# A change to a kernel

A Trainium2 kernel in raw Bass. Each change is traced through the code before it is run; then its result is given, and at the end why.

## The inputs

From the reference program:

~~~python
D_MODEL = 1024
BATCH = 1
SEQ = 256
DEPTH = 2
CHUNK = 64
Q_BLOCK = 128
LN_EPS = 1e-5
SB_HEADS = 8
SB_HEAD_DIM = 64
SB_WIDTH = SB_HEADS * SB_HEAD_DIM
RET_HEADS = 4
RET_HEAD_DIM = 128
RET_WIDTH = RET_HEADS * RET_HEAD_DIM
EVEN_IN = 3 * SB_WIDTH + 4 * RET_WIDTH
EVEN_MIX = SB_WIDTH + RET_WIDTH
DIFF_HEADS = 8
DIFF_HEAD_DIM = 64
DIFF_V_DIM = 2 * DIFF_HEAD_DIM
DIFF_QK = DIFF_HEADS * 2 * DIFF_HEAD_DIM
DIFF_VW = DIFF_HEADS * DIFF_V_DIM
ODD_IN = 2 * DIFF_QK + DIFF_VW
N_GROUPS = 4
EXPERTS_PER_GROUP = 8
N_EXPERTS = N_GROUPS * EXPERTS_PER_GROUP
TOP_K = 2
EXPERT_FF = 512
MOE_BLOCK = 128
N_EVEN = (DEPTH + 1) // 2
N_ODD = DEPTH // 2
GRID_W = 64
CTX_LEN = 256
N_MIXERS = 4
EPS = 1e-6
ROPE_THETA = 10000.0
NEG_INF = -1e30
HEAD_DIM = 64
D_FF = -(-(8 * D_MODEL) // (3 * 256)) * 256
SWA_HEADS = D_MODEL // HEAD_DIM
SWA_KV_HEADS = 4
SWA_WINDOW = 128
NA_HEADS = D_MODEL // HEAD_DIM
NA_KH = 8
NA_KW = 16
NA_QCB = 16
NA_SLAB = 2 * NA_KW
MLA_HEADS = 16
MLA_NOPE = 64
def setup_inputs(seed=0):
    out = dict(first_inputs(seed))
    for name, value in second_inputs(seed + 1).items():
        if name != "x":
            out[name + "_2"] = value
    return out
def setup_inputs(seed=0):
    import zlib
    import numpy as np
    out = dict(_drawn_inputs(seed))
    spreads = {}
    factors = {'b_ada': 2.813,
     'ret_gn_g': 8.0,
     'lambda_q1': 3.441,
     'lambda_k1': 5.108,
     'lambda_q2': 3.379,
     'lambda_k2': 4.735,
     'diff_subln_g': 8.0,
     'moe_b_group': 8.0,
     'moe_b_router': 5.877,
     'b_ada_2': 4.385,
     'g_mix_2': 8.0,
     'g_ffn_2': 2.67,
     'swa_g_q_2': 8.0,
     'swa_g_k_2': 8.0,
     'swa_sink_2': 8.0,
     'na_g_q_2': 8.0,
     'na_g_k_2': 8.0,
     'na_rpb_2': 8.0}
    for name, (base, spread) in spreads.items():
        noise = np.random.default_rng([zlib.crc32(name.encode()), seed]).standard_normal(out[name].shape)
        drawn = base * np.exp(spread * noise) if base else spread * noise
        out[name] = __import__('jax').numpy.asarray(drawn.astype(out[name].dtype))
    for name, factor in factors.items():
        out[name] = (out[name] * factor).astype(out[name].dtype)
    return out
~~~

## The kernel

This version passes the check below. Parts that the changes do not touch are left out, as marked.

~~~python
from contextlib import ExitStack
import numpy as np
import concourse.bass as bass
from concourse import mybir
F32 = mybir.dt.float32
I32 = mybir.dt.int32
ALU = mybir.AluOpType
ACT = mybir.ActivationFunctionType
AX_X = mybir.AxisListType.X
P = 128
D = 1024
KT = D // P
S = 256
# ... lines 14 to 20 left out
D_FF = 2816
FFT = D_FF // P
HQ, HKV = 16, 4
# ... lines 24 to 28 left out
RING = 12
SLOT = 2048
# ... lines 31 to 37 left out
PASSES = tuple(len(v) for v in PASS_RANKS)
# ... lines 39 to 54 left out
CONST = {}
# ... lines 56 to 63 left out
CONST_W = _at
X_BANKS, CTX_BANKS, ALL_BANKS = (0, 1, 2, 3, 4), (5, 6, 7), tuple(range(8))
# ... lines 66 to 75 stand in the diff
    steps += [("nrm", 0), ("nrm", 1), ("swap", 0)] + [("nrm", j) for j in range(2, 5)]
    steps += [("head", n) for n in range(HQ + 5)]
    steps += [("out", i) for i in range(8)] + [("sq", 1), ("rms", 1)]
    for c in range(CHUNKS):
        n = range(4 * c, min(4 * c + 4, FFT))
# ... lines 81 to 86 left out
COLS = {}
# ... lines 88 to 95 left out
def shape_constants():
# ... lines 97 to 149 left out
    half = 16
# ... lines 151 to 160 left out
def build(nc, a, out):
    ctx = ExitStack()
    with ctx:
        def sb(name, shape, dt=F32):
            return ctx.enter_context(nc.sbuf_tensor(name, shape, dt))
        def sem(name):
            return ctx.enter_context(nc.semaphore(name))
        ring = sb("ring", [P, RING, SLOT])
# ... lines 169 to 174 left out
        mod = sb("mod", [P, 4, 48, 2])
# ... lines 176 to 185 left out
        bank = [ctx.enter_context(nc.psum_tensor(f"bank{i}", [P, 512], F32)) for i in range(8)]
        def K(name):
            lo, hi = CONST[name]
            return const[:, lo:hi]
        def C(name, i=0, n=None):
            lo, hi = COLS[name]
# ... lines 192 to 194 left out
        after = first[:, 1920:2048]
# ... lines 196 to 200 left out
        def W(lo, *dims):
            n = int(np.prod(dims))
            v = work[:, lo:lo + n]
            if len(dims) == 1:
                return v
            names = "abcd"[:len(dims)]
            return v.rearrange(f"p ({' '.join(names)}) -> p {' '.join(names)}", **dict(zip(names, dims)))
        def X(lo, *dims):
            n = int(np.prod(dims))
            v = scratch[:, lo:lo + n]
            if len(dims) == 1:
                return v
            names = "abcd"[:len(dims)]
            return v.rearrange(f"p ({' '.join(names)}) -> p {' '.join(names)}", **dict(zip(names, dims)))
# ... lines 215 to 254 left out
        nq = W(0, 8, S)
# ... lines 256 to 261 stand in the diff
        hc = res[:, 1]
        uc = X(2048, KT, S)
        cq = u[:, 1]
        ck, cks, cv = ckv[:, 0:2], ckv[:, 2:4], ckv[:, 4:6]
        cz = [X(0, 512), X(512, 512), W(11520, 512), cq[:, 0:2].rearrange("p a s -> p (a s)")]
# ... lines 267 to 282 left out
        tile0, slot0 = {}, {}
        loads = []
        state = {"t": 0, "n": 0, "x": ALL_BANKS, "at": 0, "ctx": 0}
        per_pos = [0] * RING
        bank_of, nth, ahead = [], [], []
        last_in, used = [None] * 8, [0] * 8
        def new_tile(b):
            t = state["t"]
            bank_of.append(b)
            ahead.append(last_in[b])
            used[b] += 1
            nth.append(used[b])
            last_in[b] = t
            state["t"] += 1
            return t
        def x_banks(banks):
            state["x"], state["at"] = banks, 0
        def new_load(src, rel):
            r = state["n"] % RING
            per_pos[r] += 1
            loads.append((r, per_pos[r], src, rel))
            state["n"] += 1
        def job(name, tiles, sources=(), release=None):
            tile0[name] = state["t"]
            slot0[name] = len(loads)
            for _ in range(tiles):
                new_tile(state["x"][state["at"] % len(state["x"])])
                state["at"] += 1
            for i, src in enumerate(sources):
                by_tile = release is None or i == len(sources) - 1
                new_load(src, ("tile", state["t"] - 1) if by_tile else ("down", release + i + 1))
        def panel(w, g):
            return [w[g, half].rearrange("p (k n) -> p k n", n=512) for half in range(2)]
        ada_nth = {}
        def ada_jobs(L, g0, g1):
            w = a["w_ada"][L] if L < 2 else a["w_ada_2"][L - 2]
# ... lines 319 to 325 stand in the diff
                dot_nth[L, i] = len(dot_nth) + 1
                dot_at[L, i] = len(loads)
                new_load(w[i if L < 2 else i - 8].rearrange("p (k n) -> p k n", n=D), ("dots", dot_nth[L, i]))
# ... lines 329 to 332 left out
        def context_sources(kind, i):
# ... lines 334 to 341 left out
            if kind in ("gate", "up"):
                return pair("ctx_gate_up", (i + FFT * (kind == "up")) // 2)
# ... lines 344 to 350 stand in the diff
            if kind == "v3":
# ... lines 352 to 362 left out
        def ctx_jobs(*point):
            n = ctx_plan(*point)
            points[point], todo[:n] = todo[:n], []
            for kind, i in points[point]:
                if kind == "head":
                    if i < HQ:
                        ctx_tile("S", i)
# ... lines 370 to 372 left out
                        ctx_tile("T", i - 3)
                elif kind != "sq":
                    ctx_tile(kind, i)
                key, src = context_sources(kind, i)
# ... lines 377 to 381 left out
        def expert_jobs(l):
            moe_banks.append([last_in[b] for b in X_BANKS])
            for i, ranks in enumerate(PASS_RANKS[l]):
                ctx_jobs(l, i, "g")
                for ph in range(6):
                    phase_at[l, i, ph] = len(loads)
                    for rank in ranks:
                        new_load((l, rank, ph), ("phase", 6 * i + ph + 1))
                    ctx_jobs(l, i, ph)
                    if ph == 3:
                        ctx_jobs(l, i, "t")
# ... lines 393 to 402 stand in the diff
        job("adafin0a", 1)
        job("even.0", 4, panel(a["even_w_in"][0], 0))
        dot_jobs(0, 8, 12)
        job("even.1", 4, panel(a["even_w_in"][0], 1))
        dot_jobs(0, 12, 16)
# ... lines 408 to 486 left out
        for L in (2, 3):
# ... lines 488 to 513 left out
                if n >= 5 and n % 2:
                    job(f"aO{L}.{(n - 5) // 2}", 1)
# ... lines 516 to 525 stand in the diff
        NB = {2: 0, 3: 10}
        RMS_N = {2: (5, 6), 3: (7, 8)}
        U_N = {2: (8, 16), 3: (24, 32)}
# ... lines 529 to 531 left out
        def NT(L, i):
            if L == 2:
                return tile2["nrm", i]
            if i < 8:
                return tile0[f"in3.{2 + i // 4}"] + 2 * (i % 4) + 1
            return tile0[f"in3.{4 + (i - 8) // 4}"] + (1, 2, 4, 5)[i % 4]
        def IT(g, i):
# ... lines 539 to 547 stand in the diff
        moved = [sem(f"bank{i}_moved") for i in range(8)]
        loaded = [sem(f"slot{i}_loaded") for i in range(RING)]
        mloaded = [[sem(f"moe{l}_slot{i}_loaded") for i in range(RING)] for l in range(2)]
        down_used = sem("down_slot_used")
# ... lines 552 to 562 left out
        u_act, u_dve = sem("u_by_act"), sem("u_by_dve")
# ... lines 564 to 569 left out
        soft_z, soft_e, soft_p = sem("scores_shifted"), sem("exponentials_ready"), sem("probabilities_ready")
# ... lines 571 to 580 left out
        for l in range(2):
            moe.append({n: sem(f"moe{l}_{n}") for n in (
                "selected", "gathered", "xg_by_act", "xg_by_dve", "phase", "silu", "hidden", "turned", "turned_out",
                "y_by_act", "y_by_dve", "spread_ready", "scattered", "summed", "step")})
        chain_v, chain_a = sem("dve_step"), sem("act_step")
        chain_adac = sem("modulation_sums_turned")
        res_ready = sem("residual_complete")
# ... lines 588 to 593 stand in the diff
            "head_squares", "head_normed", "second_key_squares", "second_key_normed"))
        c_z, c_e, c_p = sem("ctx_maxima"), sem("ctx_exponentials"), sem("ctx_probabilities")
        def is_filled(eng, t):
            eng.wait_ge(filled[bank_of[t]], nth[t])
        def is_moved(eng, t):
            eng.wait_ge(moved[bank_of[t]], nth[t])
        def T(name, i=0):
            return tile0[name] + i
        def B(t):
            return bank[bank_of[t]]
        block = ctx.enter_context(nc.Block())
        @block.sync
        def _(sp):
            def expert_load(l, e, ph, r, landed):
                at = slice(e, e + 1) if isinstance(e, int) else bass.ds(e - 1, 1)
                if ph < 4:
                    w = a["moe_w1"] if ph < 2 else a["moe_w3"]
                    src = w[l, at, ph % 2].rearrange("a p (k n) -> p (a k) n", n=512)
                else:
                    src = a["moe_w2"][l, at, ph - 4].rearrange("a p (k n) -> p (a k) n", n=D)
                dst = ring[:, r, :].rearrange("p (k n) -> p k n", n=src.shape[2])
                sp.dma_start(dst, src).then_inc(landed, 16)
            def expert_id(at):
                return sp.value_load(info[0:1, at], min_val=1, max_val=N_EXPERTS)
            def left_over(l):
                m = moe[l]
                sp.wait_ge(info_done, 2 * l + 2)
                more = sp.value_load(info[0:1, 0:1], min_val=1, max_val=MAX_GROUPS)
                with sp.Fori(0, more) as i:
                    e = [expert_id(bass.ds(1 + RANKED + GRP * i + j, 1)) for j in range(GRP)]
                    for ph in range(6):
                        freed, first = 6 * PASSES[l] + ph - 2, 1
# ... lines 626 to 641 left out
            for n, (r, count, src, _) in enumerate(loads):
# ... lines 643 to 645 left out
                if behind:
                    l = behind[0]
                    sp.wait_ge(moe[l]["phase"], more * 6 + (6 * PASSES[l] - 2 + (n - moe_end[l]) // GRP))
                elif n >= RING:
# ... lines 650 to 654 left out
                    elif kind == "dots":
                        sp.wait_ge(dots_done, v)
                    elif kind == "phase":
                        sp.wait_ge(moe[loads[n - RING][2][0]]["phase"], v)
                    else:
                        sp.wait_ge(down_used, v)
                if isinstance(src, tuple):
                    l, rank, ph = src
                    if n == phase_at[l, 1 if l == 0 else 0, 0]:
                        sp.wait_ge(info_done, 2 * l + 1)
                    if l == 0 and rank < GRP:
                        held[rank] = FIXED[rank]
                    elif ph == 0:
                        held[rank] = expert_id(slice(1 + rank, 2 + rank))
                    expert_load(l, held[rank], ph, r, loaded[r])
# ... lines 670 to 677 stand in the diff
        def _(pe):
            def open_tile(t):
                if ahead[t] is not None:
                    is_moved(pe, ahead[t])
                return B(t)
            def mm(o, l, r, start=True, stop=True):
                return pe.matmul(o, l, r, start=start, stop=stop, skip_group_check=True)
            def slot(n):
                r, count, src, _ = loads[n]
                pe.wait_ge(loaded[r], 16 * count)
                return ring[:, r, :].rearrange("p (k n) -> p k n", n=src.shape[2])
            def panel_slots(name):
                n = slot0[name]
                s0, s1 = slot(n), slot(n + 1)
                return lambda k: (s0, s1)[k // 4][:, k % 4]
            def ada(L, g0, g1):
                pe.wait_ge(condrep_done, 1)
                for g in range(g0, g1):
# ... lines 696 to 701 left out
                    r.then_inc(filled[bank_of[t]], 1)
            def ada_sums(L, part):
# ... lines 704 to 707 left out
                lo = CONST["quad"][0]
# ... lines 709 to 712 left out
            def project(name, rhs, width, tiles=4, first_tile=0, w=None):
                w = w or panel_slots(name)
                for i in range(tiles):
                    t = T(name, first_tile + i)
                    b = open_tile(t)
                    for k in range(KT):
                        r = mm(b[:, 0:width], w(k)[:, P * i:P * i + P], rhs(k), start=k == 0, stop=k == KT - 1)
                    r.then_inc(filled[bank_of[t]], 1)
# ... lines 721 to 758 left out
                def rhs(k):
                    if k not in seen:
                        if k < U_DVE:
                            pe.wait_ge(u_dve, U_DVE * n + k + 1)
                        else:
                            pe.wait_ge(u_act, (KT - U_DVE) * n + k - U_DVE + 1)
                        seen.add(k)
                    return u[:, 0, k]
# ... lines 767 to 818 left out
                            one_tile(ctile["S", i], lambda o: [
                                (o[:, S * b:S * b + S], cq[at, i // 2, P * b:P * b + P], keys) for b in range(2)])
                        if i % 2 and i >= 5:
                            pair = (i - 5) // 2
                            is_moved(pe, ctile["T", 2 * pair])
                            is_moved(pe, ctile["T", 2 * pair + 1])
# ... lines 825 to 831 left out
                            t = ctile["T", v]
# ... lines 833 to 851 left out
                            is_moved(pe, ctile["up", 4 * c + f])
# ... lines 853 to 1069 left out
            def experts(l):
# ... lines 1071 to 1122 left out
                for i, ranks in enumerate(PASS_RANKS[l]):
                    experts = len(ranks)
                    def ranked(ph, j):
                        r, count = loads[phase_at[l, i, ph] + j][0:2]
# ... lines 1127 to 1141 left out
            def u_in(base):
                seen = set()
                def rhs(k):
                    if k not in seen:
                        pe.wait_ge(u_act, base + k + 1)
                        seen.add(k)
                    return u[:, 0, k]
                return rhs
# ... lines 1150 to 1152 left out
            def rotate(i):
                pe.wait_ge(nrm_q, i + 1)
                src = wq[:, i] if i < 8 else kx[:, i - 8]
                one_tile(RT(i), lambda o: [(o[:, 0:S], K("rot"), src)])
            def attention(L):
                for n in range(HQ + 4):
                    if n < HQ:
# ... lines 1160 to 1162 left out
                        for far in range(2):
                            for d in range(2):
                                at = slice(64 * d, 64 * d + 64)
                                kv = n // 2 // 2
                                if L == 2:
                                    q = wq[at, n // 2]
                                    own, kept = (kx, ck) if kv % 2 == d else (kxs, cks)
# ... lines 1170 to 1174 left out
                                if far:
                                    r.then_inc(filled[bank_of[tiles[d]]], 1)
                    if 2 <= n < HQ + 2:
                        v = n - 2
                        for d in range(2):
                            t = T(f"aT{L}.{v}", d)
                            z = zbuf[L][(2 * v + d) % 6]
                            pe.wait_ge(soft_p, SB0[L] + 2 * v + d + 1)
# ... lines 1183 to 1185 left out
                            r.then_inc(filled[bank_of[t]], 1)
# ... lines 1187 to 1201 left out
                                calls.append((o[64 * j:64 * j + 64, 0:S], val, pT[:, v % 4, kb], kb == 0, kb == 3))
                        one_tile(t, lambda o: calls)
# ... lines 1204 to 1227 stand in the diff
                    ctx("rms2a")
                ru = u_in(U_N[L][0])
# ... lines 1230 to 1294 left out
        def _(act):
            def f(o, i, func, **kw):
                return act.activation(o, i, func, **kw)
# ... lines 1298 to 1323 left out
            def copy_tile(t, o, width, func=ACT.Copy, **kw):
                is_filled(act, t)
                f(o, B(t)[:, 0:width], func, **kw).then_inc(moved[bank_of[t]], 1)
# ... lines 1327 to 1335 left out
                                is_moved(act, ctile["down", 4 * (CHUNKS - 1) + k // 2])
# ... lines 1337 to 1371 left out
                            t = ctile["S", i]
                            if i >= 4:
                                is_filled(act, ctile["T", i - 4])
# ... lines 1375 to 1385 left out
                            copy_tile(ctile["T", v], cpT[:, v % 2].rearrange("p a s -> p (a s)"), 512)
                    elif kind == "gate":
                        if i % 4 == 0 and i:
                            is_filled(act, ctile["down", i - 1])
# ... lines 1390 to 1473 left out
            def experts(l):
# ... lines 1475 to 1487 left out
                def one_pass(i, ctx):
# ... lines 1489 to 1495 left out
                    f(sil, bank[2][:, :], ACT.Silu).then_inc(m["silu"], 1)
# ... lines 1497 to 1500 left out
                    f(hidT.rearrange("p a b -> p (a b)"), bank[4][:, :], ACT.Copy).then_inc(m["turned_out"], 1)
# ... lines 1502 to 1504 left out
                    f(ysb[:, 0:512], bank[4][:, :], ACT.Copy).then_inc(m["y_by_act"], 1)
# ... lines 1506 to 1516 left out
            def rms(L, half, name):
                if half == 0 and L == 2:
                    act.wait_ge(x_act, 4 * KT)
                sqv = W(0, KT, S)
                for k in range(KT):
# ... lines 1522 to 1528 stand in the diff
                for k in range(KT):
                    cnt["cent"] += 1
                    act.wait_ge(cent_done, cnt["cent"])
                    f(u[:, 0, k], u[:, 0, k], ACT.Identity, bias=mod[:, L, 24 * half + k, 0:1]).then_inc(u_act, 1)
            def head_norms(L):
                def square(i):
                    if L == 3 and i < 8:
                        src = nq[:, i]
                        is_moved(act, T(f"in3.{i // 4}", i % 4))
                    elif L == 3:
                        src = nk[:, i - 8]
                        is_moved(act, IT(i // 4, i % 4))
                    else:
                        src = wq[:, i] if i < 8 else kx[:, i - 8]
# ... lines 1543 to 1545 left out
                    f(nsq(i), src, ACT.Square).then_inc(nsq_done, 1)
# ... lines 1547 to 1566 left out
            def attention(L):
                def exps(q):
                    h, qb = SEQ[q]
                    tS = T(f"aS{L}.{q // 2}", q % 2)
                    act.wait_ge(soft_z, SB0[L] + q + 1)
                    sm = tiny[:, 16 + 16 * (q % 4):32 + 16 * (q % 4)]
                    z = zbuf[L][q % 6]
                    f(z[:, S:2 * S], B(tS)[:, S:2 * S], ACT.Exp, bias=sm[:, 4:5],
                      accum_out=sm[:, 6:7]).then_inc(moved[bank_of[tS]], 1)
# ... lines 1576 to 1583 left out
                for n in range(HQ + 2):
                    for qb in range(2):
                        if n < HQ:
                            exps(2 * n + qb)
# ... lines 1588 to 1593 stand in the diff
                    ctx("rms2a")
                    head_norms(2)
                    copy_tile(T("kswap"), kxs.rearrange("p a s -> p (a s)"), 512)
                    spread(2)
                else:
                    for i in range(8):
                        copy_tile(T(f"in3.{i // 4}", i % 4), nq[:, i], S)
# ... lines 1601 to 1608 stand in the diff
            f(cond[:, :], cols[:, 0:24], ACT.Silu).then_inc(cond_done, 1)
            spread(0)
            act.wait_ge(loaded[loads[3][0]], 16)
            act.dma_start(const[:, 2 * P:CONST_W], a["const"][:, 2 * P:CONST_W]).then_inc(const_in, 16)
            act.wait_ge(loaded[loads[5][0]], 16)
# ... lines 1614 to 1623 left out
        def _(dve):
# ... lines 1625 to 1629 left out
            tt, ts, stt = dve.tensor_tensor, dve.tensor_scalar, dve.scalar_tensor_tensor
            def ada(L, g0, g1):
                for g in range(g0, g1):
# ... lines 1633 to 1636 left out
                    dve.transpose(adaT[:, :], B(t)[:, :]).then_inc(moved[bank_of[t]], 1)
# ... lines 1638 to 1656 left out
            def spread_ready(n):
                for i in range(2):
                    is_moved(dve, T(f"spread{n}", i))
            def dots(L, s0, s1):
                n = {0: 0, 1: 0 if s0 < 8 else 1, 3: 2}[L]
                for i in range(s0, s1):
                    r, count, _, _ = loads[dot_at[L, i]]
                    dve.wait_ge(loaded[r], 16 * count)
                    for c in range(2):
                        w = ring[:, r, D * c:D * c + D]
                        v = dve.tensor_tensor_reduce(out=w, in0=w, in1=spread_in[n], scale=1.0,
                                                     scalar=C("b_ada", 48 * L + 2 * i + c, 1), op0=ALU.mult, op1=ALU.add,
                                                     accum_out=mod[:, L, 2 * i + c, 0:1])
                    v.then_inc(dots_done, 1)
            def dots_ready(L, part):
                dve.wait_ge(dots_done, dot_nth[L, 7 if part == "a" else 23])
                scales(L, part)
# ... lines 1674 to 1692 left out
            def copy_tile(t, o, width):
                is_filled(dve, t)
                dve.tensor_copy(o, B(t)[:, 0:width]).then_inc(moved[bank_of[t]], 1)
# ... lines 1696 to 1723 left out
                            t = ctile["S", i]
# ... lines 1725 to 1745 left out
                                is_moved(dve, ctile["down", i - 4])
# ... lines 1747 to 2096 left out
            def experts(l):
# ... lines 2098 to 2114 left out
                def one_pass(i, ctx):
# ... lines 2116 to 2133 left out
                    tt(hid, sil, bank[3][:, :], ALU.mult).then_inc(m["hidden"], 1)
# ... lines 2135 to 2152 left out
                for k in range(KT):
                    stt(x[:, k], acc[:, k], mod[:, l, 40 + k, 0:1], x[:, k], ALU.mult, ALU.add).then_inc(res_ready, 1)
# ... lines 2155 to 2157 left out
            def rms(L, half, name):
                if half == 1:
                    for k in range(KT):
                        is_moved(dve, T(f"out{L}.{k // 4}", k % 4))
# ... lines 2162 to 2169 stand in the diff
                        ALU.mult).then_inc(cent_done, 1)
                cnt["cent"] += KT
            def add_second(L, names, gate):
                for k, t in enumerate(names):
                    is_filled(dve, t)
                    stt(x[:, k], B(t)[:, 0:S], mod[:, L, gate + k, 0:1], x[:, k], ALU.mult,
                        ALU.add).then_inc(moved[bank_of[t]], 1)
            def head_norms(L):
                def rotate(i):
# ... lines 2179 to 2182 left out
                    tt(w, B(t)[:, 0:S], rope[:, 256:512], ALU.mult).then_inc(moved[bank_of[t]], 1)
                    step(tt(v, v, rope[:, 0:256], ALU.mult))
                    tt(v, v, w, ALU.add).then_inc(nrm_done, 1)
                if L == 2:
                    dve.wait_ge(rope_in, 16)
                    for kind, i in steps2:
                        if kind == "nrm":
# ... lines 2190 to 2193 left out
                            stt(v, v, g, r, ALU.mult, ALU.mult).then_inc(nrm_q, 1)
# ... lines 2195 to 2209 left out
            def attention(L):
                def scalars(n):
                    return tiny[:, 16 + 32 * (n % 2):48 + 32 * (n % 2)].rearrange("p (d c) -> p d c", d=2)
                def shift(n):
# ... lines 2214 to 2239 left out
                    ts(sm[:, :, 4], sm[:, :, 1], -1.0, None, ALU.mult).then_inc(soft_z, 2)
                def norm(n):
                    sm = scalars(n)
                    dve.wait_ge(soft_e, SB0[L] + 2 * n + 2)
# ... lines 2244 to 2248 left out
                for n in range(HQ + 5):
# ... lines 2250 to 2252 left out
                        norm(n - 1)
# ... lines 2254 to 2279 stand in the diff
            experts(1)
# ... lines 2281 to 2283 left out
        def _(pool):
# ... lines 2285 to 2296 left out
            pool.dma_start(dist, a["first"][:, 1536:1920]).then_inc(dist_in, 16)
# ... lines 2298 to 2304 stand in the diff
                    pool.wait_ge(soft_z, SB0[3] + 4 * ((h - 4) // 2) + 3 + h % 2)
                for b in range(2):
                    src = bass.AP(rpb.tensor, h * 465 + (5 - b) * 31 + 15, [[HQ * 465 - 1, 64], [31, 6], [1, 64]])
                    pool.dma_start(btab[64 * b:64 * b + 64, h % 4], src).then_inc(bias_in[h % 4], 16)
# ... lines 2309 to 2311 left out
def lay_out(inputs):
# ... lines 2313 to 2320 left out
    def slots(v, n):
        lead, (rows_, width) = v.shape[:-2], v.shape[-2:]
        per = SLOT // n
        v = v.reshape(-1, rows_ // (per * P), per, P, width // n, n).transpose(0, 4, 1, 3, 2, 5)
        groups = (width // n,) if width > n else ()
        return np.ascontiguousarray(v).reshape(*lead, *groups, rows_ // (per * P), P, SLOT)
    def twice(v):
        return np.concatenate([v.reshape(-1, 1)] * 2)
    parts = [col(g["c"]), col(g["c_2"]), col(g["c_ctx_2"]), col(g["ln1_g"]), col(g["ln1_b"]), col(g["ln2_g"]),
# ... lines 2330 to 2336 left out
    arrays = {"cols": np.ascontiguousarray(np.concatenate(parts, 1)), "const": const, "first": first, "rope": rope}
    for name, key in (("x", "x"), ("ctx", "ctx_2")):
        arrays[name] = np.ascontiguousarray(g[key][0].T.reshape(KT, P, S).transpose(1, 0, 2))
    for name in _INS:
        arrays[name] = np.ascontiguousarray(g[name])
# ... lines 2342 to 2346 left out
    gu = g["w_gate_up_2"].reshape(2, D, 2, FFT, P)
    order = sorted(((gate_up(n, up), up, n) for n in range(FFT) for up in (0, 1)))
    g["w_gate_up_2"] = np.stack([gu[:, :, up, n] for _, up, n in order], 2).reshape(2, D, 2 * D_FF)
    def rows_of(w):
        n = w.shape[-1] // (2 * P)
        w = np.swapaxes(w, -1, -2).reshape(*w.shape[:-2], n, 2, P, D)
        return np.ascontiguousarray(np.swapaxes(w, -3, -2)).reshape(*w.shape[:-3], P, 2 * D)
    arrays["w_ada_t"] = rows_of(g["w_ada"])
    arrays["w_ada_2_t"] = rows_of(g["w_ada_2"][1, :, 2 * D:6 * D])
# ... lines 2356 to 2361 stand in the diff
    return arrays
def kernel(**inputs):
# ... lines 2364 to 2366 left out
    arrays = {f"in_{k}": v for k, v in lay_out(inputs).items()}
# ... lines 2368 to 2374 left out
~~~

## The check

Each version is built for the chip and then run in the instruction-level simulator with its race detector on. The run must end, and the outputs must be finite and agree with the reference within bounds. A version can fail by a data race, a semaphore race, a deadlock, NaN or inf, wrong values, a read of memory that it has not written, or a refusal by the build. The simulator fills memory that was never written with NaN and refuses most reads of bytes that still belong to an earlier tile.

## Change 1, to the kernel above

~~~diff
--- before.py
+++ after.py
@@ -66,10 +66,10 @@
 CHUNKS = -(-FFT // 4)
 U_DVE = 6
 NORM_PAIRS = (4, 0, 1, 2, 3)
+GU_PANELS = FFT // 2
+W_TILES = ("p1", "p6", "p5", "p3", "p2", "p7", "p4")
 def gate_up(n, up):
-    if n < FFT // 4 * 4:
-        return 2 * (n // 4) + up, n % 4
-    return 2 * (FFT // 4), n % 4 + 2 * up
+    return n // 2, n % 2 + 2 * up
 def context_steps():
     steps = [("sq", 0), ("rms", 0)]
     steps += [("q", i) for i in range(8)] + [("k", 0), ("k", 1), ("v", 0), ("v", 1)]
@@ -256,6 +256,14 @@
         nk = W(2048, 8, S)
         nv = W(4096, 2, D)
         hidden = W(0, FFT, S)
+        wsum = [W(5632 + 3072 * (1 - p), 3, 4, 2 * P) for p in range(2)]
+        dsum = [W(5632 + 1536 * p, 3, 512) for p in range(2)]
+        usum = X(256, 3, 4, P)
+        kept = [X(1792 + 768 * p, 3, 2, P) for p in range(2)]
+        hsum = [X(3328 + 384 * p, 3, P) for p in range(2)]
+        parts = X(0, 2, 4, P)
+        first_product, third_part = W(8704, 512), W(5632 + 3072 - 512, 512)
+        total = X(1024, KT, S)
         pT = X(0, 4, 4, S)
         zbuf = {2: [W(4096 + 512 * i, 512) for i in range(6)], 3: [W(6144 + 512 * i, 512) for i in range(6)]}
         btab = W(9216, 4, 6, GRID_W)
@@ -319,7 +327,7 @@
             for g in range(g0, g1):
                 ada_nth[L, g] = len(ada_nth)
                 job(f"ada{L}.{g}", 1, panel(w, g))
-        dot_at, dot_nth = {}, {}
+        dot_at, dot_nth, down_at = {}, {}, {}
         def dot_jobs(L, s0, s1):
             w = a["w_ada_t"][L] if L < 2 else a["w_ada_2_t"]
             for i in range(s0, s1):
@@ -344,7 +352,7 @@
             if kind == "down":
                 c, j = i // 4, i % 4
                 if 4 * c + 4 > FFT:
-                    return ("ctx_down", c, 0), a["w_down_2"][0, 2 * c].rearrange("p (k n) -> p k n", n=D)
+                    return ("ctx_down", c, 0), a["ctx_down_end"][0].rearrange("p (k n) -> p k n", n=D)
                 return ("ctx_down", c, j // 2), a["ctx_down"][j // 2, c].rearrange("p (k n) -> p k n", n=512)
             if kind == "k3":
                 return pair("ctx_kv3", i // 2)
@@ -393,10 +401,25 @@
                 ctx_jobs(l, i, "s")
             moe_end.append(len(loads))
             assert all(v[3][0] in ("phase", "context") for v in loads[-RING:]) and MAX_GROUPS <= 8
+        def winograd_jobs(name, g, sources):
+            x0, y0, z0 = (0, 1, 2) if g % 2 == 0 else (3, 4, 5)
+            tile0[name] = state["t"]
+            slot0[name] = len(loads)
+            for b in (x0, x0, x0, x0, y0, z0, z0):
+                new_tile(b)
+            for src in sources:
+                new_load(src, ("tile", state["t"] - 1))
         def down_jobs(L):
             v = a["w_down_2"]
-            job(f"down{L}", 8, [v[L - 2, i].rearrange("p (k n) -> p k n", n=D) for i in range(FFT // 2)],
-                release=(L - 2) * (FFT // 2 - 1))
+            tile0[f"down{L}"] = state["t"]
+            for b in (6, 4, 5, 1, 7, 3, 2):
+                new_tile(b)
+            for i in range(FFT // 2):
+                down_at[L, i] = len(loads)
+                new_load(v[L - 2, i].rearrange("p (k n) -> p k n", n=D), ("down", (L - 2) * (FFT // 2 - 1) + i + 1) if i < FFT // 2 - 1
+                         else ("tile", state["t"] - 1))
+                if L == 2 and 1 <= i < 7:
+                    dot_jobs(3, 17 + i, 18 + i)
         job("spread0", 2)
         ada_jobs(0, 0, 2)
         dot_jobs(0, 4, 8)
@@ -516,10 +539,10 @@
             for g in range(2):
                 job(f"out{L}.{g}", 4, panel(w_o, g))
             job(f"rms{L}b", 1)
-            for g in range(11):
-                job(f"gu{L}.{g}", 4, panel(a["w_gate_up_2"][L - 2], g))
-                if L == 2 and g < 8:
-                    dot_jobs(3, 8 + 2 * g, 10 + 2 * g)
+            for g in range(GU_PANELS):
+                winograd_jobs(f"gu{L}.{g}", g, panel(a["w_gate_up_2"][L - 2], g))
+                if L == 2 and g < 10:
+                    dot_jobs(3, 8 + g, 9 + g)
             down_jobs(L)
         SEQ = [(2 * (n // 2) + d, n % 2) for n in range(HQ) for d in range(2)]
         SB0 = {2: DIFF_HEADS, 3: DIFF_HEADS + len(SEQ)}
@@ -539,9 +562,13 @@
             return tile0[f"in3.{g}"] + (i if g < 2 else 2 * i if g < 4 else 3 * i)
         def RT(i):
             return tile2["rot", i]
-        def GU(L, n, up=False):
-            g, i = gate_up(n, up)
-            return tile0[f"gu{L}.{g}"] + i
+        def PT(name, product):
+            return tile0[name] + W_TILES.index(product)
+        W_SUMS = {"s1": 1, "s3": 2, "s2": 3, "s4": 4}
+        T_SUMS = {"t1": 1, "t3": 2, "t2": 3, "t4": 4}
+        SUMS_AT = {2: 0, 3: 8 * GU_PANELS}
+        TOKENS_AT = {2: 0, 3: 4 + 4 * GU_PANELS}
+        HIDDEN_AT = {2: 0, 3: 2 * GU_PANELS}
         def nsq(i, width=S):
             return X(1024 + 512 * (i % 2), width)
         filled = [sem(f"bank{i}_filled") for i in range(8)]
@@ -588,6 +615,8 @@
         nsq_done = sem("head_squares_ready")
         wroute_in = sem("router_weights_loaded")
         out_done = sem("output_stored")
+        wsum_done, tsum_done = sem("weight_sums_ready"), sem("token_sums_ready")
+        gate_done, hidden_done, x_done = sem("gate_ready"), sem("hidden_ready"), sem("residual_by_ffn")
         dist_in, x_in = sem("distances_loaded"), sem("input_loaded")
         c_sq, c_cent, c_u = sem("ctx_squares"), sem("ctx_scaled"), sem("ctx_modulated")
         c_nsq, c_nrm, c_nsq3, c_nrm3 = (sem(f"ctx_{n}") for n in (
@@ -670,8 +699,7 @@
                 else:
                     dst = ring[:, r, :].rearrange("p (k n) -> p k n", n=src.shape[2])
                     sp.dma_start(dst, src).then_inc(loaded[r], 16)
-            for i in range(8):
-                is_moved(sp, T("down3", i))
+            sp.wait_ge(x_done, 2 * KT)
             sp.dma_start(out, x).then_inc(out_done, 16)
             sp.wait_ge(out_done, 16)
         @block.tensor
@@ -1204,24 +1232,87 @@
                 for pair in range(HQ // 2):
                     is_moved(pe, T(f"aO{L}.{pair}"))
             def ffn(L):
-                rhs = u_in(U_N[L][1])
-                for g in range(11):
-                    project(f"gu{L}.{g}", rhs, S)
-                for i in range(8):
-                    open_tile(T(f"down{L}", i))
-                for n in range(FFT):
-                    is_moved(pe, GU(L, n, True))
+                ru = u_in(U_N[L][1])
+                lo, hi = slice(0, P), slice(P, S)
+                def sums_ready(at, n):
+                    pe.wait_ge(wsum_done, SUMS_AT[L] + 4 * at + W_SUMS[n])
+                def tokens_ready(at, n):
+                    pe.wait_ge(tsum_done, TOKENS_AT[L] + 4 * at + T_SUMS[n])
+                def product(g, name, w, rhs):
+                    t = PT(f"gu{L}.{g}", name)
+                    o = open_tile(t)
+                    fresh = name in ("p1", "p2", "p7")
+                    for m in range(2):
+                        for k in range(4):
+                            r = mm(o[:, P * m:P * m + P], w(k)[:, P * m:P * m + P], rhs(k), fresh and m + k == 0, k == 3)
+                    r.then_inc(filled[bank_of[t]], 1)
+                def half(g, i):
+                    s = slot(slot0[f"gu{L}.{g}"] + i)
+                    return lambda k, c: s[:, k, 2 * P * c:2 * P * c + 2 * P]
+                def early(g):
+                    w = half(g, 0)
+                    product(g, "p1", lambda k: w(k, 0), lambda k: ru(k)[:, lo])
+                def p2(g):
+                    w = half(g, 1)
+                    product(g, "p2", lambda k: w(k, 0), lambda k: ru(4 + k)[:, lo])
+                def p7(g):
+                    sums_ready(g, "s3")
+                    tokens_ready(0, "t3")
+                    w = half(g, 0)
+                    product(g, "p7", lambda k: w(k, 1), lambda k: u[:, 0, k, hi])
+                def p6(g):
+                    sums_ready(g, "s2")
+                    tokens_ready(0, "t2")
+                    product(g, "p6", lambda k: wsum[g % 2][:, 1, k], lambda k: usum[:, 1, k])
+                def p5(g):
+                    product(g, "p5", lambda k: wsum[g % 2][:, 0, k], lambda k: usum[:, 0, k])
+                def p3(g):
+                    sums_ready(g, "s4")
+                    product(g, "p3", lambda k: wsum[g % 2][:, 2, k], lambda k: u[:, 0, 4 + k, hi])
+                def p4(g):
+                    tokens_ready(0, "t4")
+                    w = half(g, 1)
+                    product(g, "p4", lambda k: w(k, 1), lambda k: usum[:, 2, k])
+                for g in range(GU_PANELS + 1):
+                    if g < GU_PANELS:
+                        early(g)
+                    if g:
+                        p5(g - 1)
+                    if g < GU_PANELS:
+                        p2(g)
+                    if g:
+                        p3(g - 1)
+                    if g < GU_PANELS:
+                        p7(g)
+                    if g:
+                        p4(g - 1)
+                    if g < GU_PANELS:
+                        p6(g)
                 for i in range(FFT // 2):
-                    w = slot(slot0[f"down{L}"] + i)
-                    for k in range(2):
-                        f = 2 * i + k
-                        for c in range(8):
-                            t = T(f"down{L}", c)
-                            r = mm(B(t)[:, 0:S], w[:, k, P * c:P * c + P], hidden[:, f], f == 0, f == FFT - 1)
-                            if f == FFT - 1:
-                                r.then_inc(filled[bank_of[t]], 1)
-                            elif k == 1 and c == 7:
-                                r.then_inc(down_used, 1)
+                    w = slot(down_at[L, i])
+                    pe.wait_ge(hidden_done, HIDDEN_AT[L] + 2 * ((i + FFT // 2) // 2 + 1))
+                    h, h2, d, e = hidden[:, i], hidden[:, i + FFT // 2], dsum[i % 2], hsum[i % 2]
+                    def part(name, lhs, rhs):
+                        t = PT(f"down{L}", name)
+                        o = B(t) if i else open_tile(t)
+                        for m in range(4):
+                            r = mm(o[:, P * m:P * m + P], lhs[:, P * m:P * m + P], rhs, i + m == 0, i == FFT // 2 - 1)
+                        if i == FFT // 2 - 1:
+                            r.then_inc(filled[bank_of[t]], 1)
+                        return r
+                    part("p1", w[:, 0, 0:512], h[:, lo])
+                    part("p2", w[:, 1, 0:512], h2[:, lo])
+                    sums_ready(GU_PANELS + i, "s2")
+                    tokens_ready(1 + i, "t2")
+                    part("p6", d[:, 1], e[:, 1])
+                    part("p5", d[:, 0], e[:, 0])
+                    sums_ready(GU_PANELS + i, "s4")
+                    part("p3", d[:, 2], h2[:, hi])
+                    part("p7", w[:, 0, 512:1024], h[:, hi])
+                    tokens_ready(1 + i, "t4")
+                    r = part("p4", w[:, 1, 512:1024], e[:, 2])
+                    if i < FFT // 2 - 1:
+                        r.then_inc(down_used, 1)
             def second(L):
                 rms_sums(f"rms{L}a", RMS_N[L][0])
                 if L == 2:
@@ -1522,7 +1613,7 @@
                     if half == 1:
                         is_moved(act, T(f"out{L}.{k // 4}", k % 4))
                     elif L == 3:
-                        is_moved(act, T("down2", k))
+                        act.wait_ge(x_done, k + 1)
                     f(sqv[:, k], x[:, k], ACT.Square).then_inc(sq_act, 1)
                 deviation(T(name), X(0, S), S, D, "eps_rms")
                 act.wait_ge(mod_done, MOD_N[L, half])
@@ -1588,6 +1679,35 @@
                     for qb in range(2):
                         if n >= 2:
                             turned(2 * (n - 2) + qb)
+            def ffn(L):
+                def pair_of(t):
+                    return B(t)[:, 0:S].rearrange("p (a n) -> p a n", a=2)
+                def keep(g, name, i):
+                    t = PT(f"gu{L}.{g}", name)
+                    is_filled(act, t)
+                    f(kept[g % 2][:, i], pair_of(t), ACT.Copy).then_inc(moved[bank_of[t]], 1)
+                for g in range(GU_PANELS + 1):
+                    if g >= 2:
+                        act.wait_ge(hidden_done, HIDDEN_AT[L] + 2 * (g - 2) + 1)
+                    if g < GU_PANELS:
+                        if g >= 2:
+                            is_moved(act, PT(f"gu{L}.{g - 2}", "p2"))
+                        keep(g, "p1", 0)
+                    if g:
+                        keep(g - 1, "p5", 2)
+                        t = PT(f"gu{L}.{g - 1}", "p3")
+                        is_filled(act, t)
+                        f(hidden[:, 2 * g - 2:2 * g, P:S], pair_of(t), ACT.Silu).then_inc(moved[bank_of[t]], 1)
+                    if g < GU_PANELS:
+                        is_moved(act, PT(f"gu{L}.{g}", "p2"))
+                        v = hidden[:, 2 * g:2 * g + 2, 0:P]
+                        f(v, v, ACT.Silu).then_inc(gate_done, 1)
+                        if g >= 2:
+                            act.wait_ge(hidden_done, HIDDEN_AT[L] + 2 * (g - 2) + 2)
+                        keep(g, "p6", 1)
+                t = PT(f"down{L}", "p1")
+                is_filled(act, t)
+                f(first_product, B(t)[:, :], ACT.Copy).then_inc(moved[bank_of[t]], 1)
             def second(L):
                 rms(L, 0, f"rms{L}a")
                 if L == 2:
@@ -1601,8 +1721,7 @@
                     head_norms(3)
                 attention(L)
                 rms(L, 1, f"rms{L}b")
-                for n in range(FFT):
-                    copy_tile(GU(L, n), hidden[:, n], S, ACT.Silu)
+                ffn(L)
             act.dma_start(cols[:, :], a["cols"]).then_inc(cols_in, 16)
             act.dma_start(const[:, 0:2 * P], a["const"][:, 0:2 * P]).then_inc(ident_in, 16)
             act.wait_ge(cols_in, 16)
@@ -2162,8 +2281,7 @@
                 elif L == 2:
                     dve.wait_ge(x_act, 4 * KT)
                 else:
-                    for k in range(KT):
-                        is_moved(dve, T("down2", k))
+                    dve.wait_ge(x_done, KT)
                 invert(T(name), X(0, S))
                 for k in range(KT):
                     stt(u[:, 0, k], x[:, k], mod[:, L, 24 * half + 8 + k, 0:1], X(0, S), ALU.mult,
@@ -2254,26 +2372,141 @@
                     if n >= 6 and n % 2 == 0:
                         pair = (n - 6) // 2
                         copy_tile(T(f"aO{L}.{pair}"), u[:, 0, pair], S)
+            def slot_loaded(n):
+                r, count, src, _ = loads[n]
+                dve.wait_ge(loaded[r], 16 * count)
+                return ring[:, r, :].rearrange("p (k n) -> p k n", n=src.shape[2])
+            def weight_sums(L, g, names):
+                s0, s1 = (slot_loaded(slot0[f"gu{L}.{g}"] + i) for i in range(2))
+                a11, a12, a21, a22 = s0[:, :, 0:2 * P], s1[:, :, 0:2 * P], s0[:, :, 2 * P:], s1[:, :, 2 * P:]
+                block_sums(L, g, names, a11, a12, a21, a22, wsum[g % 2])
+            def block_sums(L, at, names, a11, a12, a21, a22, to):
+                base = SUMS_AT[L] + 4 * at
+                for n in names:
+                    if n == "s1":
+                        r = tt(to[:, 0], a21, a22, ALU.add)
+                    elif n == "s3":
+                        dve.wait_ge(wsum_done, base + W_SUMS["s1"])
+                        r = tt(a21, a11, a21, ALU.subtract)
+                    elif n == "s2":
+                        dve.wait_ge(wsum_done, base + W_SUMS["s1"])
+                        r = tt(to[:, 1], to[:, 0], a11, ALU.subtract)
+                    else:
+                        dve.wait_ge(wsum_done, base + W_SUMS["s2"])
+                        r = tt(to[:, 2], a12, to[:, 1], ALU.subtract)
+                    r.then_inc(wsum_done, 1)
+            def token_sums(L, at, b11, b12, b21, b22, to, halves=None):
+                base = TOKENS_AT[L] + 4 * at
+                if halves:
+                    halves(0)
+                tt(to[:, 0], b12, b11, ALU.subtract).then_inc(tsum_done, 1)
+                if halves:
+                    halves(1)
+                dve.wait_ge(tsum_done, base + T_SUMS["t1"])
+                tt(b12, b22, b12, ALU.subtract).then_inc(tsum_done, 1)
+                tt(to[:, 1], b22, to[:, 0], ALU.subtract).then_inc(tsum_done, 1)
+                dve.wait_ge(tsum_done, base + T_SUMS["t2"])
+                tt(to[:, 2], b21, to[:, 1], ALU.subtract).then_inc(tsum_done, 1)
+            def ffn(L):
+                lo, hi = slice(0, P), slice(P, S)
+                def pair_of(t):
+                    return B(t)[:, 0:S].rearrange("p (a n) -> p a n", a=2)
+                def u_half(i):
+                    dve.wait_ge(u_act, U_N[L][1] + 4 * i + 4)
+                def down_sums(i):
+                    n = FFT // 2
+                    if i >= 2:
+                        dve.wait_ge(down_used, (n - 1) * (L - 2) + i - 1)
+                    else:
+                        is_filled(dve, PT(f"gu{L}.{GU_PANELS - 2}", "p3"))
+                    w = slot_loaded(down_at[L, i])
+                    block_sums(L, GU_PANELS + i, ("s1", "s3", "s2", "s4"), w[:, 0, 0:512], w[:, 1, 0:512],
+                               w[:, 0, 512:1024], w[:, 1, 512:1024], dsum[i % 2])
+                    dve.wait_ge(hidden_done, HIDDEN_AT[L] + 2 * ((i + n) // 2 + 1))
+                    token_sums(L, 1 + i, hidden[:, i, lo], hidden[:, i, hi], hidden[:, i + n, lo], hidden[:, i + n, hi],
+                               hsum[i % 2])
+                token_sums(L, 0, u[:, 0, 0:4, lo], u[:, 0, 0:4, hi], u[:, 0, 4:8, lo], u[:, 0, 4:8, hi], usum, u_half)
+                for g in range(GU_PANELS + 1):
+                    name, last = f"gu{L}.{g}", f"gu{L}.{g - 1}"
+                    if g + 1 < GU_PANELS:
+                        if g:
+                            is_filled(dve, PT(last, "p5"))
+                        weight_sums(L, g + 1, ("s1", "s3"))
+                    elif g < GU_PANELS:
+                        down_sums(0)
+                    if g:
+                        t = PT(last, "p7")
+                        is_moved(dve, PT(last, "p5"))
+                        is_filled(dve, t)
+                        v = kept[(g - 1) % 2]
+                        tt(v[:, 2], v[:, 2], pair_of(t), ALU.add).then_inc(moved[bank_of[t]], 1)
+                    if g < GU_PANELS:
+                        t = PT(name, "p2")
+                        is_moved(dve, PT(name, "p1"))
+                        is_filled(dve, t)
+                        tt(hidden[:, 2 * g:2 * g + 2, lo], kept[g % 2][:, 0], pair_of(t), ALU.add)\
+                            .then_inc(moved[bank_of[t]], 1)
+                    if g:
+                        is_moved(dve, PT(last, "p7"))
+                        is_moved(dve, PT(last, "p3"))
+                        h = hidden[:, 2 * g - 2:2 * g, hi]
+                        tt(h, h, v[:, 2], ALU.mult).then_inc(hidden_done, 1)
+                    if g + 1 < GU_PANELS:
+                        if g:
+                            is_filled(dve, PT(last, "p3"))
+                        weight_sums(L, g + 1, ("s2", "s4"))
+                    if g:
+                        t = PT(last, "p4")
+                        is_moved(dve, PT(last, "p6"))
+                        is_filled(dve, t)
+                        tt(v[:, 1], v[:, 1], pair_of(t), ALU.add).then_inc(moved[bank_of[t]], 1)
+                        is_moved(dve, t)
+                        dve.wait_ge(gate_done, GU_PANELS * (L - 2) + g)
+                        h = hidden[:, 2 * g - 2:2 * g, lo]
+                        tt(h, h, v[:, 1], ALU.mult).then_inc(hidden_done, 1)
+                    if L == 2 and g < 10:
+                        if g == 0:
+                            spread_ready(2)
+                        dots(3, 8 + g, 9 + g)
+                for i in range(1, FFT // 2):
+                    down_sums(i)
+                    if L == 2 and i < 7:
+                        dots(3, 17 + i, 18 + i)
+                if L == 2:
+                    dots_ready(3, "b")
+                def sum_of(o, one, name):
+                    t = PT(f"down{L}", name)
+                    is_filled(dve, t)
+                    return tt(o, one, B(t)[:, :].rearrange("p (a n) -> p a n", a=4), ALU.add)
+                def add_half(c):
+                    for k in range(4 * c, 4 * c + 4):
+                        stt(x[:, k], total[:, k], mod[:, L, 40 + k, 0:1], x[:, k], ALU.mult, ALU.add).then_inc(x_done, 1)
+                def freed(r, name):
+                    t = PT(f"down{L}", name)
+                    r.then_inc(moved[bank_of[t]], 1)
+                    is_moved(dve, t)
+                one = first_product.rearrange("p (a n) -> p a n", a=4)
+                third = third_part.rearrange("p (a n) -> p a n", a=4)
+                is_moved(dve, PT(f"down{L}", "p1"))
+                freed(sum_of(total[:, 0:4, lo], one, "p2"), "p2")
+                freed(sum_of(parts[:, 0], one, "p6"), "p6")
+                freed(sum_of(parts[:, 1], parts[:, 0], "p5"), "p5")
+                freed(sum_of(total[:, 0:4, hi], parts[:, 1], "p3"), "p3")
+                sum_of(total[:, 4:8, hi], parts[:, 1], "p7")
+                freed(sum_of(third, parts[:, 0], "p7"), "p7")
+                add_half(0)
+                freed(sum_of(total[:, 4:8, lo], third, "p4"), "p4")
+                add_half(1)
             def second(L):
                 rms(L, 0, f"rms{L}a")
                 if L == 2:
                     spread(2, KT)
                 head_norms(L)
                 attention(L)
+                weight_sums(L, 0, ("s1", "s3", "s2", "s4"))
                 add_second(L, [T(f"out{L}.{k // 4}", k % 4) for k in range(8)], 16)
                 rms(L, 1, f"rms{L}b")
-                for n in range(FFT):
-                    t = GU(L, n, True)
-                    is_moved(dve, GU(L, n))
-                    is_filled(dve, t)
-                    tt(hidden[:, n], hidden[:, n], B(t)[:, 0:S], ALU.mult).then_inc(moved[bank_of[t]], 1)
-                    if L == 2 and n % 2 and n < 16:
-                        if n == 1:
-                            spread_ready(2)
-                        dots(3, 8 + n - 1, 8 + n + 1)
-                if L == 2:
-                    dots_ready(3, "b")
-                add_second(L, [T(f"down{L}", k) for k in range(8)], 40)
+                ffn(L)
             even()
             experts(0)
             odd()
@@ -2298,7 +2531,8 @@
             route_weights(1)
             pool.wait_ge(res_ready, 2 * KT)
             pool.dma_start(rope, a["rope"]).then_inc(rope_in, 16)
-            pool.wait_ge(soft_z, SB0[3])
+            is_filled(pool, PT(f"gu2.{GU_PANELS - 1}", "p3"))
+            is_filled(pool, PT(f"gu2.{GU_PANELS - 1}", "p6"))
             rpb = a["na_rpb"]
             for h in range(HQ):
                 if h >= 4:
@@ -2356,6 +2590,8 @@
     g["w_ada"] = g["w_ada"][:, :, 0:2 * D]
     for name in PANELS:
         arrays[name] = slots(g[name], 512)
+    arrays["ctx_down_end"] = slots(g["w_down_2"][0, 512 * (FFT // 4):], D)
+    g["w_down_2"] = np.swapaxes(g["w_down_2"].reshape(2, 2, FFT // 2, P, D), 1, 2).reshape(2, D_FF, D)
     for name in ("moe_w2", "w_down_2"):
         arrays[name] = slots(g[name], D)
     arrays["na_rpb"] = np.ascontiguousarray(np.broadcast_to(g["na_rpb_2"].reshape(1, -1), (GRID_W, HQ * 465)))
~~~

### Trace

1. Hunks in order.
   - `gate_up` becomes 2 gate + 2 up tiles per panel. New `GU_PANELS` = 11 and `W_TILES`.
   - New views: `wsum`, `dsum`, `first_product`, `third_part` in `work`; `usum`, `kept`, `hsum`, `parts`, `total` in `scratch`.
   - `down_at` is new. The last context down load reads `ctx_down_end`.
   - `winograd_jobs` takes banks 0-2 or 3-5. `down_jobs` takes seven banks and interleaves dots 18..23.
   - The gate/up job loop has dots 8..17. `PT` and the count bases are new.
   - Five semaphores are new. The final store waits `x_done`.
   - PE `ffn`, ACT `ffn` and DVE `ffn` are rewritten. The layer-3 `rms` waits `x_done`.
   - The pool bias wait moves. `lay_out` permutes `w_down_2`.

2. Algebra of gate/up. Slot 0 holds input tiles 0-3, slot 1 holds 4-7; columns 0:256 are gate, 256:512 up. So a11, a12 produce gate and a21, a22 produce up. With s1=a21+a22, s2=s1-a11, s3=a11-a21, s4=a12-s2, t1=b12-b11, t2=b22-t1, t3=b22-b12, t4=b21-t2:
   - gate lo = p1+p2
   - gate hi = p1+p6+p5+p3
   - up hi = p1+p6+p5+p7
   - up lo = p1+p6+p7+p4

   Bank x accumulates p1, p6, p5, p3; bank z accumulates p7, p4. `kept` 0, 1, 2 are snapshots after p1, p6, p5. DVE forms kept2+p7 and kept1+(p7+p4). The signs agree, t4 being negated and added.

3. PSUM bits. `fresh and m + k == 0` sets start only on the first matmul of p1, p2, p7. The Trainium skill's PSUM page says this clears the whole bank's bits, so the m=1 columns overwrite first and then add. p6, p5, p3, p4 find set bits and add. Does PE order match tile order in bank x? PE runs p1(g), p7(g), p6(g), then p5(g), p3(g) one trip later; the tile list is p1, p6, p5, p3. Each opens after the preceding one is moved, so no reader shares the bank with the writer.

4. Could the three-engine pipeline deadlock?
   - g=0: PE issues p1, p2, p7, p6. p6 needs p1 moved by ACT. ACT then needs p2 moved by DVE, which needs only p1 moved and p2 filled.
   - g=5: PE p1(5) needs p3(3) moved, ACT trip 4. p5(4) needs p6(4) moved, end of ACT trip 4, which waits `hidden_done` 2*2+2=6, the end of DVE trip 3. DVE trip 5 waits p5(4) filled, then p5(4) moved, in ACT trip 5, whose first wait is 2*3+1=7, reached in DVE trip 4. PE p4(4) needs p7(4) moved, which DVE does before it needs p4(4).
   - g=11: DVE waits `gate_done` 11; ACT has made 11.

   No wait points at a later step of its own cycle.

5. Counts. `wsum_done`: 4*(11+11)=88 per layer, base 8*11=88. `tsum_done`: 4*(1+11)=48, base 4+44=48. `hidden_done`: 22, base 22. DVE order is panel 0 whole, then s1,s3 / s2,s4 for each next panel, then down 0 at index 11: monotonic with the named offsets. `down_used` is 10 per layer, matching the load release values.

6. Reuse of `wsum`. s1(g+1) overwrites row 0 read by p5(g-1): `is_filled(dve, PT(last, "p5"))`. s2, s4 overwrite rows read by p6, p3: `is_filled(dve, PT(last, "p3"))`, and p6 precedes p3 on PE, whose matmuls complete in order. In-place s3 on a21 follows s1; only p7 reads it on PE, after `sums_ready(g, "s3")`. In-place t3 on u[0:4, hi] has no earlier PE reader, since p1 takes lo. s2, s4, t2 and t4 each wait for the value they consume.

7. Reuse of `kept`. Row 0 waits p2(g-2) moved; row 2 for g-1 waits `hidden_done` 2(g-2)+1, beyond group g-3; row 1 waits 2(g-2)+2. The multiplies wait p7, p3 and p4 moved, so their operands are complete.

8. Addresses, in words.
   - `work`: hidden 0..5632; wsum[1] 5632..8704; wsum[0] 8704..11776; dsum 5632..7168 and 7168..8704; third_part 8192..8704; first_product 8704..9216; btab 9216..10752. The printed `W(11520, 512)` reaches 12032, so all fit.
   - `scratch`: deviation 0..256; usum 256..1792; kept 1792..3328; hsum 3328..4096; parts 0..1024; total 1024..3072.

   wsum[0] meets zbuf[3][5] at 8704..9216: is it written while PE still reads it? `weight_sums(L, 0, ...)` follows the copy of the last aO tile, whose fill follows all transposes. It closes.

9. btab against wsum[0] in layer 2. Pool DMAs now wait for gu2.10 p3 and p6 filled. Those are the last readers of wsum[0]; p5(10) is before p3(10). first_product stops at 9216. In layer 3 DVE itself last reads btab before wsum[0] is written. The removed wait on `soft_z` is covered by this later point.

10. Down product. `lay_out` puts row blocks i and i+11 in slot i, and PE pairs `hidden[:, i]` with `hidden[:, i + 11]`. i=0 waits `hidden_done` 12 (groups 0..5); i=10 waits 22. dsum/hsum at i=2 wait `down_used` 1, at i=10 wait 9. For i=0, 1 the p3(9) fill covers wsum[1]. Each bank gets start only at i+m==0, then overwrites on clear bits. Banks 6,4,5,1,7,3,2 are distinct, and each opens after its last tile is moved.

11. Ring order. Dots are 8..17 then 18..23, in DVE's own order. down7 reuses down1's slot, needing `down_used` 2, while its consumer waits for 6 anyway. gu panels 0 to 9 in layer 2 use 3 loads each, so 12 slots hold four groups and DVE leads by at most two. Panel release is p4's fill, after PE waited s4, so DVE reads are covered too. In `weight_sums(L, 0)` before the out copies, gu0's slots depend on loads twelve back, beyond the four out loads, so on earlier projection panels.

12. Final combination. total lo = p1+p2; parts0 = p1+p6; parts1 = +p5; hi = +p3; second hi = parts1+p7; third = parts0+p7; second lo = third+p4. Each `freed` waits on its own increment. total[4:8, hi] carries no increment, but the next add and p4's add are waited before `add_half(1)` and DVE is FIFO. The first `x_done` comes after p7's final fill, and only p4 (w and hsum) may remain, so ACT squares over W(0..2048) do not touch anything PE still reads. parts[0] is free before `deviation`, which needs all eight squares.

13. Operands. Each DVE add has at most one PSUM input; all start at partition 0; shapes, such as [P,4,256], [P,512], [P,4,128] and [P,2,128], match on both sides. `ctx_down_end` covers rows 2560..2816, giving (1, P, 2048), the same bytes as the earlier slot 10. The permutation comes after the printed gate/up work; where `ctx_down` is built is left out. Five more semaphores are added; the old total cannot be formed.

14. Left out: the address of `spread_in[2]`, which now stays live until down step 6, and other layer-2 tenants of `work` above 7168. pT covers the whole `scratch` range in attention, so `spread_in[2]`, filled before it, is outside scratch. No printed line places it in wsum.

15. Weighing. No fault was found in algebra, counts, order or reuse. The riskiest new access is the wsum[0] region shared with btab, closed by `is_filled(pool, PT(f"gu2.{GU_PANELS - 1}", "p3"))`. The remaining doubt is the unseen addresses and fp32 error growth from the sums, which should be small. The forecast is a pass.

Verdict before the run: it passes the check (chance of passing: 80 in 100).

### Result

The version passed the check. It also gave the right result on a Trainium2 chip.

## Why change 1 passed

A near version deadlocked:

~~~text
DeadlockException: Deadlock detected!
simulate(): machine quiescent with 18 timeline(s) still parked — deadlock:
  core 0 I-10058: parked on SemWait { wait: SyncWait { sync_type: semaphore, id: 123, ant_name: Some("slot7_loaded"), wait_mode: sem_ge_imm, wait_value: Some(736), wait_reg: None }, receive_overhead_ns: 12 }
  core 0 I-13425: parked on SemWait { wait: SyncWait { sync_type: semaphore, id: 104, ant_name: Some("bank4_filled"), wait_mode: sem_ge_imm, wait_value: Some(50), wait_reg: None }, receive_overhead_ns: 8 }
[cut]
~~~

From that version to this one:

~~~diff
--- before.py
+++ after.py
@@ -417,5 +417,6 @@
             for i in range(FFT // 2):
                 down_at[L, i] = len(loads)
-                new_load(v[L - 2, i].rearrange("p (k n) -> p k n", n=D), ("down", (L - 2) * (FFT // 2) + i + 1))
+                new_load(v[L - 2, i].rearrange("p (k n) -> p k n", n=D), ("down", (L - 2) * (FFT // 2 - 1) + i + 1) if i < FFT // 2 - 1
+                         else ("tile", state["t"] - 1))
                 if L == 2 and 1 <= i < 7:
                     dot_jobs(3, 17 + i, 18 + i)
@@ -1244,5 +1245,5 @@
                     for m in range(2):
                         for k in range(4):
-                            r = mm(o[:, P * m:P * m + P], w(k)[:, P * m:P * m + P], rhs(k), fresh and k == 0, k == 3)
+                            r = mm(o[:, P * m:P * m + P], w(k)[:, P * m:P * m + P], rhs(k), fresh and m + k == 0, k == 3)
                     r.then_inc(filled[bank_of[t]], 1)
                 def half(g, i):
@@ -1292,22 +1293,24 @@
                     pe.wait_ge(hidden_done, HIDDEN_AT[L] + 2 * ((i + FFT // 2) // 2 + 1))
                     h, h2, d, e = hidden[:, i], hidden[:, i + FFT // 2], dsum[i % 2], hsum[i % 2]
-                    for name, lhs, rhs, s_, t_ in (
-                            ("p1", w[:, 0, 0:512], h[:, lo], None, None), ("p2", w[:, 1, 0:512], h2[:, lo], None, None),
-                            ("p6", d[:, 1], e[:, 1], "s2", "t2"), ("p5", d[:, 0], e[:, 0], None, None),
-                            ("p3", d[:, 2], h2[:, hi], "s4", None), ("p7", w[:, 0, 512:1024], h[:, hi], None, None),
-                            ("p4", w[:, 1, 512:1024], e[:, 2], None, "t4")):
+                    def part(name, lhs, rhs):
                         t = PT(f"down{L}", name)
                         o = B(t) if i else open_tile(t)
-                        if s_:
-                            sums_ready(GU_PANELS + i, s_)
-                        if t_:
-                            tokens_ready(1 + i, t_)
                         for m in range(4):
-                            r = mm(o[:, P * m:P * m + P], lhs[:, P * m:P * m + P], rhs, i == 0, i == FFT // 2 - 1)
-                        if i == FFT // 2 - 1 and name != "p4":
+                            r = mm(o[:, P * m:P * m + P], lhs[:, P * m:P * m + P], rhs, i + m == 0, i == FFT // 2 - 1)
+                        if i == FFT // 2 - 1:
                             r.then_inc(filled[bank_of[t]], 1)
-                    if i == FFT // 2 - 1:
-                        r.then_inc(filled[bank_of[t]], 1)
-                    else:
+                        return r
+                    part("p1", w[:, 0, 0:512], h[:, lo])
+                    part("p2", w[:, 1, 0:512], h2[:, lo])
+                    sums_ready(GU_PANELS + i, "s2")
+                    tokens_ready(1 + i, "t2")
+                    part("p6", d[:, 1], e[:, 1])
+                    part("p5", d[:, 0], e[:, 0])
+                    sums_ready(GU_PANELS + i, "s4")
+                    part("p3", d[:, 2], h2[:, hi])
+                    part("p7", w[:, 0, 512:1024], h[:, hi])
+                    tokens_ready(1 + i, "t4")
+                    r = part("p4", w[:, 1, 512:1024], e[:, 2])
+                    if i < FFT // 2 - 1:
                         r.then_inc(down_used, 1)
             def second(L):
~~~

The easiest place to break was ring release. `down_used` rises once for each down step with `i < FFT // 2 - 1`, so 10 times per layer. The last load of layer 2 must therefore be released by something else: `else ("tile", state["t"] - 1)`, the fill of the final p4 tile, with layer 3 starting from base 10.

The near version used `(L - 2) * (FFT // 2) + i + 1` for every load. Layer 2's last down load asked for 11, while layer 2 gives only 10. The eleventh increment comes from layer 3's own down product, behind the load that reuses the slot 12 loads later. The SP queue stops there and every later load with it. The message fits: one timeline waits `slot7_loaded` at 736, which is 16 × 46, a load never issued; the one on `bank4_filled` is likely downstream. The rule comes from the code's own counts.

The near version also set start on each column block (`fresh and k == 0`, `i == 0`). By the Trainium skill's PSUM page this clears the bits of the whole bank, so later products would overwrite the earlier blocks' sums. The run ended in the deadlock, so its outputs were not compared and this fault was not shown. `fresh and m + k == 0` and `i + m == 0` prevent it.

The trace in hindsight. Step 5 decided the near version's fault: "`down_used` is 10 per layer, matching the load release values"; recounted, the requests are 1 to 10 and 11 to 20. It did not spell out that the eleventh load is released by a tile. Step 3 closed the other risk, start once per bank. Recounted and holding: 88 and 48 as layer bases, 12 and 22 for `hidden_done`, down7 on down1's slot (position 13 against 1), wsum[0] at 8704..11776. Step 14 rested on left-out lines for `spread_in[2]`, and step 11's claim about the slots before gu0 partly did. The run settles both for this build, as well as the semaphore total and the growth of rounding error; the chip's result was right too.

To carry over. When a ring's release moves to a counter that skips the last step of each phase, count increments per phase against the value every load asks for, especially the last load of the first phase. When column blocks share a PSUM bank on the same partitions and an earlier block is still added to after a later one has started, check that start is set on no matmul but the first.
